# A change to a kernel

A Trainium2 kernel in raw Bass. Each change is traced through the code before it is run; then its result is given, and at the end why.

## The inputs

From the reference program:

~~~python
D_MODEL = 1024
BATCH = 1
SEQ = 512
DEPTH = 1
PLE_DIM = 256
ATTN_HEADS = 8
ATTN_HEAD_DIM = 64
ATTN_WIDTH = ATTN_HEADS * ATTN_HEAD_DIM
Q_BLOCK = 128
CONV_WIDTH = ATTN_WIDTH
CONV_K = 3
N_BRANCH = 2
PEER_HEADS = 8
PEER_NKEYS = 128
PEER_N_EXPERTS = PEER_NKEYS * PEER_NKEYS
PEER_QDIM = 256
PEER_HALF = PEER_QDIM // 2
PEER_TOPK = 16
TOKEN_CHUNK = 128
EPS = 1e-6
IN_SIZES = [ATTN_WIDTH, ATTN_WIDTH, ATTN_WIDTH, ATTN_HEADS,
            CONV_WIDTH, CONV_WIDTH, CONV_WIDTH, D_MODEL, D_MODEL]
IN_TOTAL = sum(IN_SIZES)
IN_SPLITS = np.cumsum(IN_SIZES)[:-1].tolist()
kernel_name = "fox_shortconv_peer_hybrid"
_drawn_inputs = setup_inputs
def setup_inputs(seed: int = 0) -> dict:
    key = jax.random.key(seed)
    ks = jax.random.split(key, 20)
    D = D_MODEL
    f32 = jnp.float32
    nrm = lambda k, shape, s: jax.random.normal(k, shape, f32) * s
    return {
        "x": nrm(ks[0], (BATCH, SEQ, D), 1.0),
        "p": nrm(ks[1], (DEPTH, BATCH, SEQ, PLE_DIM), 1.0),
        "g_mix": 1.0 + nrm(ks[2], (DEPTH, D), 0.02),
        "w_in": nrm(ks[3], (DEPTH, D, IN_TOTAL), D ** -0.5),
        "b_f": jax.random.uniform(ks[4], (DEPTH, ATTN_HEADS), f32, 1.0, 6.0),
        "conv_w": nrm(ks[5], (DEPTH, CONV_K, CONV_WIDTH), CONV_K ** -0.5),
        "w_branch": nrm(ks[6], (DEPTH, N_BRANCH, ATTN_WIDTH, D), ATTN_WIDTH ** -0.5),
        "w_out": nrm(ks[7], (DEPTH, D, D), D ** -0.5),
        "g_ffn": 1.0 + nrm(ks[8], (DEPTH, D), 0.02),
        "w_peer_q": nrm(ks[9], (DEPTH, D, PEER_HEADS, PEER_QDIM), D ** -0.5),
        "peer_k1": nrm(ks[10], (DEPTH, PEER_HEADS, PEER_NKEYS, PEER_HALF), PEER_HALF ** -0.5),
        "peer_k2": nrm(ks[11], (DEPTH, PEER_HEADS, PEER_NKEYS, PEER_HALF), PEER_HALF ** -0.5),
        "peer_u": nrm(ks[12], (DEPTH, PEER_N_EXPERTS, D), D ** -0.5),
        "peer_v": nrm(ks[13], (DEPTH, PEER_N_EXPERTS, D), PEER_HEADS ** -0.5),
        "g_ple": 1.0 + nrm(ks[14], (DEPTH, D), 0.02),
        "w_ple_gate": nrm(ks[15], (DEPTH, D, D), D ** -0.5),
        "w_ple_proj": nrm(ks[16], (DEPTH, PLE_DIM, D), PLE_DIM ** -0.5),
        "g_final": 1.0 + nrm(ks[17], (D,), 0.02),
    }
def setup_inputs(seed=0):
    import zlib
    import numpy as np
    out = dict(_drawn_inputs(seed))
    spreads = {}
    factors = {'g_ple': 42.925, 'g_final': 8.249}
    for name, (base, spread) in spreads.items():
        noise = np.random.default_rng([zlib.crc32(name.encode()), seed]).standard_normal(out[name].shape)
        drawn = base * np.exp(spread * noise) if base else spread * noise
        out[name] = __import__('jax').numpy.asarray(drawn.astype(out[name].dtype))
    for name, factor in factors.items():
        out[name] = (out[name] * factor).astype(out[name].dtype)
    return out
~~~

## The kernel

This version passes the check below. Parts that the changes do not touch are left out, as marked.

~~~python
from contextlib import ExitStack
import concourse.bass as bass
from concourse import mybir
F32 = mybir.dt.float32
F32R = mybir.dt.float32r
BF16 = mybir.dt.bfloat16
U32 = mybir.dt.uint32
ALU = mybir.AluOpType
ACT = mybir.ActivationFunctionType
AX = mybir.AxisListType
P = 128
T = 512
TT = T // P
D = 1024
DC = D // P
HEADS = 8
PAIRS = HEADS // 2
HD = 64
CW = 512
CC = CW // P
TAPS = 3
PH = 8
NK = 128
TOPK = 16
HK = PH * TOPK
CAND = TOPK * TOPK
PLE = 256
EPS = 1e-6
MASKED = -3.0e38
UW = 1024
U_V = 0
U_MIX = U_V + 4
N_MIX = 5 * PAIRS
U_MERGE = U_MIX + N_MIX
N_MERGE = 3 * DC
U_OUT = U_MERGE + N_MERGE
U_PQ = U_OUT + DC
N_PQ = 2 * PH
U_DENSE = U_PQ + N_PQ
GB = 4
GROUPS = NK // GB
ROUTE_U = 32
GATE_U = 16
EARLY = (ROUTE_U + GATE_U * TT) // GB
U_GATE = U_DENSE + ROUTE_U
U_S0 = U_GATE + GATE_U * TT
U_V0 = U_S0 + GB
U_SV = U_V0 + GB * EARLY
U_PLE = U_DENSE + 2 * NK
N_UNITS = U_PLE + DC + 2
RAW = 4
SL = 8
MIX = ["q", "k"]
for _i in range(PAIRS):
    MIX += ["C", "x"] + (["q", "k"] if _i < PAIRS - 1 else []) + ["B"]
PAIR_CHUNKS = [36, 36, 40, 32]
def pair_share(pair, s):
    start, n = sum(PAIR_CHUNKS[:pair]), PAIR_CHUNKS[pair]
    return range(start + n * s // (2 * TT), start + n * (s + 1) // (2 * TT))
GT = 32
CH = T // GT
HB = 8
QUAD = 4
EXP_AT = (7, 13, 18, 23)
CHOSEN_AT = (9, 15, 21, 28)
def peer_block_kernel(nc, xT, pT, stream, w_f, b_f, conv_w, gains, keysT, gate_dram, gelu_dram, outT):
    ctx = ExitStack()
    with ctx:
        def sb(name, shape, dt, where=ctx):
            return where.enter_context(nc.sbuf_tensor(name, shape, dt))
        def sem(name):
            return ctx.enter_context(nc.semaphore(name))
        x = sb("x", [P, DC, T], F32)
# ... lines 74 to 83 left out
        iota_nk = sb("iota_nk", [P, NK], F32)
# ... lines 85 to 129 left out
        i1T = sb("i1T", [P, T], F32, rt)
        i2T = sb("i2T", [P, T], F32, rt)
        gT = sb("gT", [P, T], F32, rt)
        gT_h = sb("gT_h", [P, T], F32R, rt)
        gT_l = sb("gT_l", [P, T], F32R, rt)
# ... lines 135 to 142 left out
        top = sb("top", [P, PH, TOPK], F32, rs)
        topj = sb("topj", [P, PH, TOPK], U32, rs)
        rank = sb("rank", [P, 2, HK], U32, rs)
        rankb = sb("rankb", [P, 2, HK], BF16, rs)
        onehot = sb("onehot", [P, HK, TOPK], BF16, rs)
        gsum = sb("gsum", [P, 2, PH], F32, rs)
        chosen = sb("chosen", [P, 2, 3, HK], F32, rs)
        rs.close()
        gs = ExitStack()
        hot = sb("hot", [P, 2, 3, HB, NK], F32R, gs)
        stage = sb("stage", [P, 2, NK, GT], F32, gs)
        gs.close()
        rt.close()
        ex = ExitStack()
        gate = sb("gate", [P, 2, CH, GB, GT], F32, ex)
        gelu_in = sb("gelu_in", [P, 2, GB, T], F32, ex)
        wt = sb("wt", [P, 2, T], F32, ex)
        act_h = sb("act_h", [P, 2, GB, T], F32R, ex)
        act_l = sb("act_l", [P, 2, GB, T], F32R, ex)
# ... lines 162 to 172 left out
        psum = [ctx.enter_context(nc.psum_tensor(f"bank{b}", [P, T], F32)) for b in range(8)]
# ... lines 174 to 216 left out
        pq_out = sem("pq_out")
        sc_ready = sem("sc_ready")
        sc_out = sem("sc_out")
        top_ready = sem("top_ready")
        gexp = sem("gexp")
        chosen_ready = sem("chosen_ready")
        chT_ready = sem("chT_ready")
        chT_out = sem("chT_out")
        hot_ready = sem("hot_ready")
        sc_used = sem("sc_used")
        hot_own = sem("hot_own")
        quad_done = sem("quad_done")
        quad_out = sem("quad_out")
        stage_out = [sem(f"stage_out{i}") for i in range(2)]
        gelu_out = [sem(f"gelu_out{i}") for i in range(4)]
        early_done = sem("early_done")
        gelu_back = [sem(f"gelu_back{i}") for i in range(2)]
        gate_in = [sem(f"gate_in{i}") for i in range(2)]
        gelu_done = sem("gelu_done")
        wcopy = sem("wcopy")
# ... lines 237 to 249 left out
        def by_act(m):
            return sum(k in "qkC" for k in MIX[:m])
        def by_dve(m):
            return sum(k in "xB" for k in MIX[:m])
        def wait_mix_out(eng, m):
            if MIX[m] in "qkC":
                eng.wait_ge(mix_act, by_act(m) + 1)
            else:
                eng.wait_ge(mix_dve, by_dve(m) + 1)
        @block.sync
        def _(sp):
# ... lines 261 to 266 left out
            with sp.Fori(1, N_UNITS // SL) as i:
                for u in range(SL):
                    sp.wait_ge(lo_done, SL * i + (u - RAW + 1))
                    sp.dma_start(raw[:, u % RAW, :],
                                 stream[bass.ds(SL * i + u, 1)].rearrange("o p w -> p (o w)")).then_inc(raw_in[u % RAW], 16)
            for n in range(N_UNITS // SL * SL, N_UNITS):
                sp.wait_ge(lo_done, n - RAW + 1)
# ... lines 274 to 279 left out
        def _(pool):
            nc.gpsimd.memset(mean_w[:], 1.0 / D).then_inc(consts, 1)
            nc.gpsimd.memset(ones[:], 1.0).then_inc(consts, 1)
            nc.gpsimd.memset(eps[:], EPS).then_inc(consts, 1)
            nc.gpsimd.memset(ident[:], 0.0).then_inc(consts, 1)
            nc.gpsimd.memset(tri[:], 1.0).then_inc(consts, 1)
            nc.gpsimd.memset(mask[:], 0.0).then_inc(consts, 1)
            pool.wait_ge(consts, 6)
            nc.gpsimd.affine_select(out=ident[:], in_=ident[:], compare_op=ALU.not_equal, fill=1.0, base=0,
                                    pattern=[[-1, P]], channel_multiplier=1).then_inc(consts2, 1)
# ... lines 290 to 292 left out
                                    pattern=[[-1, P]], channel_multiplier=1).then_inc(consts2, 1)
            nc.gpsimd.iota(iota_nk[:], pattern=[[1, NK]], base=0, channel_multiplier=0,
                           allow_small_or_imprecise_dtypes=True).then_inc(consts2, 1)
            nc.gpsimd.iota(iota_k[:], pattern=[[1, TOPK]], base=0, channel_multiplier=0,
                           allow_small_or_imprecise_dtypes=True).then_inc(consts2, 1)
            def low(u, unit):
                pool.wait_ge(hi_done, unit + 1)
                nc.gpsimd.tensor_tensor(wl[:, u, :], raw[:, u % RAW, :], wh[:, u, :].bitcast(F32),
                                        ALU.subtract).then_inc(lo_done, 1)
            for u in range(SL):
                low(u, u)
            with pool.Fori(1, N_UNITS // SL) as i:
                for u in range(SL):
                    low(u, SL * i + u)
            for n in range(N_UNITS // SL * SL, N_UNITS):
                low(n % SL, n)
        @block.tensor
        def _(pe):
            def three(out, ah, al, bh, bl, start, stop):
                nc.tensor.matmul(out, ah, bh, start=start, stop=False)
                nc.tensor.matmul(out, ah, bl, start=False, stop=False)
                return nc.tensor.matmul(out, al, bh, start=False, stop=stop)
            def w(part, n, c):
                return part[:, n % SL, c * P:(c + 1) * P]
            def project(n, bank, c0=0, c1=DC):
                for c in range(c0, c1):
                    if c == 0:
                        pe.wait_ge(lo_done, n + 1)
                    last = three(psum[bank][:], w(wh, n, c), w(wl, n, c), hh[:, c, :], hl[:, c, :], c == 0, c == DC - 1)
                if c1 == DC:
                    last.then_inc(unit_used, 1)
                return last
            def project_pair(n, bank, chunks_ready, before):
                pe.wait_ge(lo_done, n + 2)
                for c in range(DC):
                    pe.wait_ge(chunks_ready, before + c + 1)
                    for k in range(2):
                        last = three(psum[bank + k][:], w(wh, n + k, c), w(wl, n + k, c), hh[:, c, :], hl[:, c, :],
                                     c == 0, c == DC - 1)
                        if c == DC - 1:
                            last.then_inc(unit_used, 1)
            def norm_sums(k):
                pe.wait_ge(sq_used, DC * (k + 1))
                for tt in range(TT):
                    last = nc.tensor.matmul(psum[6][:, tt:tt + 1], rstd[:, tt * P:(tt + 1) * P], mean_w[:], start=True, stop=True)
                last.then_inc(sum_ready, 1)
                for tt in range(TT):
                    cols = slice(tt * P, (tt + 1) * P)
                    pe.wait_ge(diag_ready, TT * k + tt + 1)
                    last = nc.tensor.matmul(psum[7][:, cols], ones[:], rstd[:, cols], start=True, stop=True)
                last.then_inc(row_ready, 1)
# ... lines 344 to 368 left out
            def rows(e):
                return slice(0, HD + 2) if e == 0 else slice(0, P)
            def transposes(g):
                e, qi = (g // TT) % 2, g % TT
                pe.wait_ge(probs_ready, g + 1)
                if g >= 1:
                    pe.wait_ge(pT_out, g)
                for kj in range(qi + 1):
                    last = nc.tensor.transpose(psum[5][:, kj * P:(kj + 1) * P], probs[g % 3][:, kj * P:(kj + 1) * P], ident[:])
                last.then_inc(pT_ready, 1)
            def values(g):
                pair, e, qi = g // (2 * TT), (g // TT) % 2, g % TT
                pe.wait_ge(pT_out, g + 1)
                if g % (2 * TT) == 0 and pair >= 2:
                    pe.wait_ge(pair_out, pair - 1)
                head = 2 * pair + e
                for kj in range(qi + 1):
                    last = nc.tensor.matmul(psum[6 + pair % 2][HD * e:HD * (e + 1), qi * P:(qi + 1) * P],
                                            v_sb[:, kj, head * HD:(head + 1) * HD], probsT[:, kj * P:(kj + 1) * P],
                                            start=kj == 0, stop=kj == qi)
                last.then_inc(pv_done, 1)
# ... lines 390 to 443 left out
            def score(n):
                pe.wait_ge(pq_out, n + 1)
                if n == 0:
                    pe.wait_ge(keys_in, 16)
                if n >= 2:
                    pe.wait_ge(sc_out, n - 1)
                for tt in range(TT):
                    last = nc.tensor.matmul(psum[2 + n % 2][:, tt * NK:(tt + 1) * NK], qT[:, n % 2, tt * P:(tt + 1) * P],
                                            keys[:, n, :], start=True, stop=True)
                last.then_inc(sc_ready, 1)
# ... lines 454 to 460 left out
            score(N_PQ - 1)
            def block_scores(slot, lo_needed, bank, c0=0, c1=DC):
                for c in range(c0, c1):
                    if c == 0:
                        pe.wait_ge(lo_done, lo_needed)
                    cols = slice(c * P, (c + 1) * P)
                    last = three(psum[bank][:], wh[:, slot, cols], wl[:, slot, cols], hh[:, c, :], hl[:, c, :],
                                 c == 0, c == DC - 1)
                if c1 == DC:
                    last.then_inc(unit_used, 1)
            def chosen_transposed(tt):
                for k in range(3):
                    pe.wait_ge(chosen_ready, 3 * tt + k + 1)
                    nc.tensor.transpose(psum[4 + k][:, tt * P:(tt + 1) * P], chosen[:, tt % 2, k, :], ident[:]).then_inc(chT_ready, 1)
            pe.wait_ge(sc_out, N_PQ)
            for u in range(ROUTE_U):
                for tt in range(TT):
                    if CHOSEN_AT[tt] == u:
                        chosen_transposed(tt)
                if u < 2:
                    pe.wait_ge(pq_out, N_PQ)
                else:
                    pe.wait_ge(early_done, u - 1)
                block_scores(u % SL, U_DENSE + u + 1, u % 2)
            for tt in range(TT):
                if CHOSEN_AT[tt] == ROUTE_U:
                    chosen_transposed(tt)
            quads, share = P // QUAD, GATE_U * DC * QUAD // P
            def gates_of(i, first):
                for q in range(quads):
                    if not (first and q < 4):
                        pe.wait_ge(quad_out, quads * i + (q - 3))
                    batch = q * QUAD // HB
                    pe.wait_ge(hot_ready, P // HB * i + (batch + 1))
                    u, c0 = q * share // DC, q * share % DC
                    if c0 == 0:
                        pe.wait_ge(early_done, GATE_U * i + (ROUTE_U + u - 1))
                        pe.wait_ge(lo_done, U_GATE + GATE_U * i + (u + 1))
                    slot = (U_GATE + u) % SL
                    for n in range(3 * share):
                        c, which = c0 + n // 3, n % 3
                        cols = slice(c * P, (c + 1) * P)
                        last = nc.tensor.matmul(psum[u % 2][:], (wl if which == 2 else wh)[:, slot, cols],
                                                (hl if which == 1 else hh)[:, c, :],
                                                start=c == 0 and which == 0, stop=c == DC - 1 and which == 2)
                        if n < 2 * QUAD:
                            k, part = n // 2, n % 2
                            tok = q * QUAD % HB + k
                            small = nc.tensor.matmul(psum[2 + q % 4][:, k * NK:(k + 1) * NK], hot[:, batch % 2, 0, tok, :],
                                                     hot[:, batch % 2, 1 + part, tok, :], start=part == 0, stop=part == 1)
                            if n == 2 * QUAD - 1:
                                small.then_inc(quad_done, 1)
                    if c0 + share == DC:
                        last.then_inc(unit_used, 1)
            pe.wait_ge(chT_out, 3)
            gates_of(0, True)
            with pe.Fori(1, TT) as i:
                gates_of(i, False)
            def scores_of(first_slot, unit0, blocks_before):
                for j in range(GB):
                    if blocks_before is not None:
                        pe.wait_ge(w_done, blocks_before + (j + 1))
                    block_scores(first_slot + j, unit0 + (j + 1), j)
            def values_of(first_slot, unit0, parity, blocks, outs_before):
                pe.wait_ge(lo_done, unit0 + GB)
                pe.wait_ge(wsplit, blocks)
                for dc in range(DC):
                    if outs_before is not None or dc >= 4:
                        pe.wait_ge(o_out, (0 if outs_before is None else outs_before) + (dc - 3))
                    for j in range(GB):
                        last = three(psum[4 + dc % 4][:], wh[:, first_slot + j, dc * P:(dc + 1) * P],
# ... lines 532 to 535 left out
                    if dc < DC - 1:
                        last.then_inc(o_ready, 1)
            pe.wait_ge(quad_out, T // QUAD)
            pe.wait_ge(early_done, GB * EARLY)
            scores_of(U_S0 % SL, U_S0, None)
# ... lines 541 to 545 left out
            def turn_of(g, q, i):
                unit0 = U_SV + 2 * GB * (g + q - EARLY - 1)
                scores_of(U_SV % SL, unit0 + 16 * i, GB * (g + q - 1) + 8 * i)
                values_of((U_SV + GB) % SL, unit0 + GB + 16 * i, (g + q - 1) % 2, GB * (g + q) + 8 * i,
                          DC * (g + q - 1) + 16 * i)
# ... lines 551 to 554 left out
            values_of((U_PLE - GB) % SL, U_PLE - GB, (GROUPS - 1) % 2, NK, DC * (GROUPS - 1))
            pe.wait_ge(w_done, NK)
            pe.wait_ge(pp_split, 4)
            for half in range(2):
# ... lines 559 to 577 left out
        def _(act):
            for dst, src in ((gain, gains), (wf, w_f), (bfb, b_f), (convw, conv_w)):
                act.dma_start(dst[:], src).then_inc(const_in, 16)
            def high(n, turn=None):
                act.wait_ge(raw_in[n % RAW], 16 * (n // RAW + 1) if turn is None else turn)
                nc.scalar.activation(wh[:, n % SL, :], raw[:, n % RAW, :], ACT.Copy).then_inc(hi_done, 1)
            def next_high(n, i=None):
                if i is None:
                    if n + SL < N_UNITS:
                        act.wait_ge(unit_used, n + 1)
                        high(n + SL)
                else:
                    step, i = i
                    act.wait_ge(unit_used, step * i + (n + 1))
                    high(n + SL, 16 * step // RAW * i + 16 * ((n + SL) // RAW + 1))
            def square(k, sqb, c):
                if c >= 2:
                    act.wait_ge(sq_used, DC * k + c - 1)
                nc.scalar.activation(sqb[:, c % 2, :], x[:, c, :], ACT.Square).then_inc(sq_ready, 1)
            def root(k):
                act.wait_ge(sum_ready, k + 1)
                nc.scalar.activation(factor[:], psum[6][:, 0:TT], ACT.Sqrt, bias=eps[:]).then_inc(std_ready, 1)
            def norm(k, hfb, highs=()):
                root(k)
                for c in range(DC):
                    act.wait_ge(hf_ready, DC * k + c + 1)
                    nc.scalar.activation(hh[:, c, :], hfb[:, c % 2, :], ACT.Copy).then_inc(hh_ready, 1)
                    for after, n in highs:
                        if after == c:
                            high(n)
# ... lines 608 to 625 left out
            def gate_rows(pair):
                if pair == 0:
                    act.wait_ge(cum_out, 2)
                if pair >= 2:
                    act.wait_ge(logits_ready, 2 * TT * (pair - 1))
                for e, (rq, rk) in enumerate(((HD, HD + 1), (0, 1))):
                    h = 2 * pair + e
                    act.dma_start(qa[rq:rq + 1, pair % 2, e, :], cum[h:h + 1, :]).then_inc(aug_in[pair % 2], 16)
                    act.dma_start(ka[rk:rk + 1, pair % 2, e, :], ncum[h:h + 1, :]).then_inc(aug_in[pair % 2], 16)
# ... lines 635 to 659 left out
            def probs_out(g):
                act.wait_ge(pT_ready, g + 1)
                if g >= 1:
                    act.wait_ge(pv_done, g)
                qi = g % TT
                nc.scalar.activation(probsT[:, 0:(qi + 1) * P], psum[5][:, 0:(qi + 1) * P], ACT.Copy).then_inc(pT_out, 1)
# ... lines 666 to 687 left out
            for dc in range(DC):
                b = 4 * (dc % 2)
                for k, buf in enumerate((sig_a, sig_c)):
# ... lines 691 to 693 left out
                    elif dc == 0:
                        act.wait_ge(pv_done, 2 * TT * PAIRS)
                        act.wait_ge(mix_dve, by_dve(len(MIX)))
                    nc.scalar.activation(buf[:, dc % 2, :], psum[b + k][:], ACT.Sigmoid).then_inc(sig_done, 1)
                    next_high(U_MERGE + 3 * dc + k)
                next_high(U_MERGE + 3 * dc + 2)
            for c in range(DC):
                if c == 0:
                    act.wait_ge(unit_used, U_OUT)
                act.wait_ge(mg_out, c + 1)
                nc.scalar.activation(hh[:, c, :], merged[:, c, :], ACT.Copy).then_inc(mh_ready, 1)
            act.dma_start(keys[:], keysT).then_inc(keys_in, 16)
            for c in range(DC):
# ... lines 707 to 710 left out
            def score_out(n):
                act.wait_ge(sc_ready, n + 1)
                if n >= 2:
                    act.wait_ge(sc_used, n - 1)
                nc.scalar.activation(scores[:, n % 2], psum[2 + n % 2][:].rearrange("p (t n) -> p t n", t=TT),
                                     ACT.Copy).then_inc(sc_out, 1)
            for n in range(N_PQ):
                act.wait_ge(unit_used, U_PQ + n + 1)
                if n >= 2:
                    act.wait_ge(sc_ready, n - 1)
                nc.scalar.activation(qT[:, n % 2, :], psum[n % 2][:], ACT.Copy).then_inc(pq_out, 1)
                next_high(U_PQ + n)
                if n >= 1:
                    score_out(n - 1)
            score_out(N_PQ - 1)
            def early_gelu(bank, buf, used, before):
                act.wait_ge(unit_used, used)
                if before is not None:
                    act.wait_ge(gelu_out[buf], before)
                nc.scalar.activation(gout[:, buf, :], psum[bank][:], ACT.Gelu).then_inc(early_done, 1)
            def store_gelu(buf, done, block):
                act.wait_ge(early_done, done)
                act.dma_start(gelu_dram[block], gout[:, buf, :]).then_inc(gelu_out[buf], 16)
            for u in range(ROUTE_U):
                for tt in range(TT):
                    if EXP_AT[tt] == u:
                        act.wait_ge(top_ready, tt + 1)
                        nc.scalar.activation(top[:], top[:], ACT.Exp).then_inc(gexp, 1)
                early_gelu(u % 2, u % 4, U_DENSE + u + 1, 16 * (u // 4) if u >= 4 else None)
                next_high(U_DENSE + u)
                store_gelu(u % 4, u + 1, u)
            quads = P // QUAD
            def gates_of(i, first):
                for q in range(quads):
                    chunk, k = divmod(q, GT // QUAD)
                    act.wait_ge(quad_done, quads * i + (q + 1))
                    if k == 0 and not (first and chunk < 2):
                        act.wait_ge(stage_out[chunk % 2], 32 * i + 16 * (chunk // 2))
                    nc.scalar.activation(stage[:, chunk % 2, :, QUAD * k:QUAD * (k + 1)].rearrange("p a t -> p t a"),
                                         psum[2 + q % 4][:].rearrange("p (t a) -> p t a", t=QUAD), ACT.Copy).then_inc(quad_out, 1)
                    if q % (quads // GATE_U) == quads // GATE_U - 1:
                        u = q // (quads // GATE_U)
                        early_gelu(u % 2, u % 4, U_GATE + GATE_U * i + (u + 1),
                                   16 * (ROUTE_U // 4) + 16 * (GATE_U // 4) * i + 16 * (u // 4))
                        if first:
                            next_high(U_GATE + u)
                        else:
                            next_high(U_GATE + u, (GATE_U, i))
                        store_gelu(u % 4, GATE_U * i + (ROUTE_U + u + 1),
                                   ROUTE_U + u if first else bass.ds(GATE_U * i + (ROUTE_U + u), 1))
                    if k == GT // QUAD - 1:
                        act.wait_ge(quad_out, quads * i + (q + 1))
                        dst = gate_dram[chunk] if first else gate_dram[bass.ds((P // GT) * i + chunk, 1)].rearrange("o b a t -> (o b) a t")
                        act.dma_start(dst, stage[:, chunk % 2]).then_inc(stage_out[chunk % 2], 16)
            gates_of(0, True)
            with act.Fori(1, TT) as i:
                gates_of(i, False)
            for par in range(2):
                act.wait_ge(stage_out[par], 16 * (CH // 2))
            for buf in range(4):
                act.wait_ge(gelu_out[buf], 16 * (GB * EARLY // 4))
            def load_gates(parity, blocks):
                act.dma_start(gate[:, parity], gate_dram[:, :, blocks, :].rearrange("c b a t -> b c a t")).then_inc(gate_in[parity], 16)
            def load_gelus(parity, blocks):
                act.dma_start(gelu_in[:, parity], gelu_dram[blocks].rearrange("a b t -> b a t")).then_inc(gelu_back[parity], 16)
            def gelus(unit0, i=None):
                for j in range(GB):
                    act.wait_ge(unit_used, unit0 + (j + 1) if i is None else 16 * i + (unit0 + (j + 1)))
                    nc.scalar.activation(psum[j][:], psum[j][:], ACT.Gelu).then_inc(gelu_done, 1)
                    next_high(unit0 + j, None if i is None else (16, i))
            def highs_after(unit0, i=None):
                for j in range(GB):
                    next_high(unit0 + j, None if i is None else (16, i))
# ... lines 784 to 799 left out
            def turn_of(g, q, i):
                unit0 = U_SV + 2 * GB * (g + q - EARLY - 1)
                gelus(unit0, i)
                if i is None:
                    act.wait_ge(w_done, GB * g)
                    load_gates((g + 1) % 2, slice(GB * (g + 1), GB * (g + 2)))
                else:
                    act.wait_ge(w_done, GB * (g + q) + 8 * i)
                    load_gates((g + q + 1) % 2, bass.ds(GB * (g + q + 1) + 8 * i, GB))
                highs_after(unit0 + GB, i)
# ... lines 810 to 813 left out
            for g in (GROUPS - 2, GROUPS - 1):
# ... lines 815 to 819 left out
                highs_after(unit0 + GB)
            act.wait_ge(w_done, NK)
            act.dma_start(pt[:], pT).then_inc(p_in, 16)
            for c in range(DC):
# ... lines 824 to 841 left out
        def _(dve):
            chain = [0]
            def mark(ins):
                chain[0] += 1
                ins.then_inc(dve_own, 1)
            def link(ins):
                mark(ins)
                dve.wait_ge(dve_own, chain[0])
            def add_square(k, sqb, c):
                dve.wait_ge(sq_ready, DC * k + c + 1)
                if c == 0:
                    nc.vector.tensor_copy(rstd[:], sqb[:, 0, :]).then_inc(sq_used, 1)
                else:
                    dve.wait_ge(sq_used, DC * k + c)
                    nc.vector.tensor_tensor(rstd[:], rstd[:], sqb[:, c % 2, :], ALU.add).then_inc(sq_used, 1)
# ... lines 857 to 921 left out
            def pair_done(pair):
                dve.wait_ge(pv_done, 2 * TT * (pair + 1))
                bank = psum[6 + pair % 2]
                link(nc.vector.tensor_copy(attn_h[:, pair, :], bank[:]))
                nc.vector.tensor_tensor(attn_l[:, pair, :], bank[:], attn_h[:, pair, :].bitcast(F32),
                                        ALU.subtract).then_inc(pair_out, 1)
# ... lines 928 to 948 left out
            for dc in range(DC):
# ... lines 950 to 953 left out
                link(nc.vector.tensor_tensor(sig_c[:, dc % 2, :], psum[b + 3][:], sig_c[:, dc % 2, :], ALU.mult))
                nc.vector.tensor_tensor(merged[:, dc, :], sig_a[:, dc % 2, :], sig_c[:, dc % 2, :], ALU.add).then_inc(mg_out, 1)
            for c in range(DC):
                dve.wait_ge(mg_out, c + 1)
                dve.wait_ge(mh_ready, c + 1)
                nc.vector.tensor_tensor(hl[:, c, :], merged[:, c, :], hh[:, c, :].bitcast(F32), ALU.subtract).then_inc(ml_ready, 1)
            for dc in range(DC):
                dve.wait_ge(unit_used, U_OUT + dc + 1)
                nc.vector.tensor_tensor(x[:, dc, :], psum[dc % 4][:], x[:, dc, :], ALU.add).then_inc(wo_out, 1)
                if dc >= 1:
                    add_square(1, sq1, dc - 1)
# ... lines 965 to 985 left out
            for tt in range(TT):
# ... lines 987 to 1001 left out
                for side in range(2):
# ... lines 1003 to 1009 left out
                    link(nc.vector.tensor_tensor(hot4, hot4, ii[:, :, side, :].unsqueeze(2).to_broadcast([P, PH, TOPK, TOPK]),
                                                 ALU.mult))
                    nc.vector.tensor_reduce(chosen[:, tt % 2, side, :], onehot[:], AX.X, ALU.add).then_inc(chosen_ready, 1)
                dve.wait_ge(gexp, tt + 1)
                link(nc.vector.tensor_reduce(gsum[:, 0, :], top[:], AX.X, ALU.add))
                link(nc.vector.reciprocal(gsum[:, 0, :], gsum[:, 0, :]))
                nc.vector.tensor_tensor(chosen[:, tt % 2, 2, :].rearrange("p (h k) -> p h k", h=PH), top[:],
                                        gsum[:, 0, :].unsqueeze(2).to_broadcast([P, PH, TOPK]),
                                        ALU.mult).then_inc(chosen_ready, 1)
            dve.wait_ge(chT_ready, 3 * TT)
            nc.vector.tensor_copy(i1T[:], psum[4][:]).then_inc(chT_out, 1)
            nc.vector.tensor_copy(i2T[:], psum[5][:]).then_inc(chT_out, 1)
            nc.vector.tensor_copy(gT[:], psum[6][:]).then_inc(chT_out, 1)
            dve.wait_ge(chT_out, 3)
            link(nc.vector.tensor_copy(gT_h[:], gT[:]))
            link(nc.vector.tensor_tensor(gT_l[:], gT[:], gT_h[:].bitcast(F32), ALU.subtract))
            def one_hots(buf, batch, first):
                if not first:
                    dve.wait_ge(quad_done, HB // QUAD * batch - HB // QUAD)
                at = slice(HB * batch, HB * batch + HB) if first else bass.ds(HB * batch, HB)
                keys_b = iota_nk[:].unsqueeze(1).to_broadcast([P, HB, NK])
                first_key = hot[:, buf, 2].bitcast(F32)
                nc.vector.tensor_tensor(hot[:, buf, 2], keys_b, i1T[:, at].unsqueeze(2).to_broadcast([P, HB, NK]),
                                        ALU.is_equal).then_inc(hot_own, 1)
                nc.vector.tensor_tensor(hot[:, buf, 0], keys_b, i2T[:, at].unsqueeze(2).to_broadcast([P, HB, NK]), ALU.is_equal)
                dve.wait_ge(hot_own, 2 * batch + 1)
                nc.vector.tensor_tensor(hot[:, buf, 1], first_key,
                                        gT_h[:, at].bitcast(F32).unsqueeze(2).to_broadcast([P, HB, NK]), ALU.mult).then_inc(hot_own, 1)
                dve.wait_ge(hot_own, 2 * batch + 2)
                nc.vector.tensor_tensor(hot[:, buf, 2], first_key,
                                        gT_l[:, at].bitcast(F32).unsqueeze(2).to_broadcast([P, HB, NK]), ALU.mult).then_inc(hot_ready, 1)
            for k in range(2):
                one_hots(k, k, True)
            with dve.Fori(1, T // HB // 2) as i:
                for k in range(2):
                    one_hots(k, 2 * i + k, False)
            def weigh(parity, blocks, gate_turn, early_turn, buffer_free):
                for j in range(GB):
                    if early_turn is None:
                        dve.wait_ge(gelu_done, blocks + (j + 1 - GB * EARLY))
                        gelu = psum[j][:]
                    else:
                        gelu = gelu_in[:, parity, j, :]
                    if j == 0:
                        dve.wait_ge(gate_in[parity], gate_turn)
                        if early_turn is not None:
                            dve.wait_ge(gelu_back[parity], early_turn)
                        if buffer_free is not None:
                            dve.wait_ge(unit_used, buffer_free)
                    nc.vector.tensor_tensor(wt[:, j % 2, :].rearrange("p (c t) -> p c t", c=CH),
                                            gelu.rearrange("p (c t) -> p c t", c=CH), gate[:, parity, :, j, :],
                                            ALU.mult).then_inc(w_done, 1)
                    dve.wait_ge(w_done, blocks + (j + 1))
                    nc.vector.tensor_copy(act_h[:, parity, j, :], wt[:, j % 2, :]).then_inc(wcopy, 1)
                    dve.wait_ge(wcopy, blocks + (j + 1))
                    nc.vector.tensor_tensor(act_l[:, parity, j, :], wt[:, j % 2, :], act_h[:, parity, j, :].bitcast(F32),
                                            ALU.subtract).then_inc(wsplit, 1)
            def add_values(outs, unit0, squares=False):
                for dc in range(DC):
                    if dc < DC - 1:
                        dve.wait_ge(o_ready, outs + (dc + 1))
                    else:
                        dve.wait_ge(unit_used, unit0 + GB)
                    nc.vector.tensor_tensor(x[:, dc, :], psum[4 + dc % 4][:], x[:, dc, :], ALU.add).then_inc(o_out, 1)
                    if squares and dc >= 1:
                        add_square(2, sq2, dc - 1)
            SENT = DC - 1
# ... lines 1077 to 1087 left out
            def turn_of(g, q, i):
                unit0 = U_SV + 2 * GB * (g + q - EARLY - 1)
                weigh((g + q) % 2, GB * (g + q) + 8 * i, 16 * ((g + q) // 2 + 1) + 16 * i, None, None)
                add_values(SENT * (g + q - 1) + 2 * SENT * i, unit0 + GB + 16 * i)
# ... lines 1092 to 1103 left out
            for dc in range(DC):
                dve.wait_ge(ple_sig, dc + 1)
                link(nc.vector.tensor_tensor(upd[:, dc % 2, :], psum[2 + dc % 4][:], sg[:, dc % 2, :], ALU.mult))
                nc.vector.tensor_tensor(x[:, dc, :], x[:, dc, :], upd[:, dc % 2, :], ALU.add).then_inc(ple_out, 1)
                if dc >= 1:
                    add_square(3, sq2, dc - 1)
# ... lines 1110 to 1112 left out
    def tiles(w):
        k, n = w.shape
        return w.reshape(k // P, P, n // P, P).transpose(2, 1, 0, 3).reshape(n // P, P, -1)
    q, k, v, _, B, C, xc, ga, gc = np.split(w_in, np.cumsum([CW, CW, CW, HEADS, CW, CW, CW, D]), axis=1)
    vt = v.reshape(4, 2, P, CW).transpose(0, 2, 1, 3).reshape(4, P, UW)
    parts = {n: tiles(a) for n, a in (("q", q), ("k", k), ("C", C), ("x", xc), ("B", B))}
    at = dict.fromkeys(parts, 0)
# ... lines 1120 to 1139 left out
    for half in range(2):
        units += [emb[half]] + list(gate[4 * half:4 * half + 4])
    return np.stack(units)
def kernel(**inputs):
# ... lines 1144 to 1161 left out
    args = {n: nc.dram_tensor(n, v.shape, mybir.dt.from_np(v.dtype), kind="ExternalInput").ap() for n, v in arrays.items()}
    gate_dram = nc.dram_tensor("gate_dram", (CH, P, NK, GT), F32, kind="Internal").ap()
    gelu_dram = nc.dram_tensor("gelu_dram", (GB * EARLY, P, T), F32, kind="Internal").ap()
    outT = nc.dram_tensor("outT", (DC, P, T), F32, kind="ExternalOutput").ap()
# ... lines 1166 to 1169 left out
~~~

## The check

Each version is built for the chip and then run in the instruction-level simulator with its race detector on. The run must end, and the outputs must be finite and agree with the reference within bounds. A version can fail by a data race, a semaphore race, a deadlock, NaN or inf, wrong values, a read of memory that it has not written, or a refusal by the build. The simulator fills memory that was never written with NaN and refuses most reads of bytes that still belong to an earlier tile.

## Change 1, to the kernel above

~~~diff
--- before.py
+++ after.py
@@ -59,8 +59,10 @@
     return range(start + n * s // (2 * TT), start + n * (s + 1) // (2 * TT))
 GT = 32
 CH = T // GT
-HB = 8
 QUAD = 4
+QUADS = P // QUAD
+HOTS = 4
+LATER = [(QUADS - q - 1) % 3 for q in range(3)]
 EXP_AT = (7, 13, 18, 23)
 CHOSEN_AT = (9, 15, 21, 28)
 def peer_block_kernel(nc, xT, pT, stream, w_f, b_f, conv_w, gains, keysT, gate_dram, gelu_dram, outT):
@@ -149,7 +151,8 @@
         chosen = sb("chosen", [P, 2, 3, HK], F32, rs)
         rs.close()
         gs = ExitStack()
-        hot = sb("hot", [P, 2, 3, HB, NK], F32R, gs)
+        hot2 = sb("hot2", [P, HOTS, QUAD, NK], F32R, gs)
+        hot1 = sb("hot1", [P, HOTS, QUAD, 2, NK], F32R, gs)
         stage = sb("stage", [P, 2, NK, GT], F32, gs)
         gs.close()
         rt.close()
@@ -223,8 +226,10 @@
         chT_ready = sem("chT_ready")
         chT_out = sem("chT_out")
         hot_ready = sem("hot_ready")
+        equal_ready = sem("equal_ready")
+        high_out = sem("high_out")
+        high_ready = sem("high_ready")
         sc_used = sem("sc_used")
-        hot_own = sem("hot_own")
         quad_done = sem("quad_done")
         quad_out = sem("quad_out")
         stage_out = [sem(f"stage_out{i}") for i in range(2)]
@@ -299,9 +304,30 @@
                 pool.wait_ge(hi_done, unit + 1)
                 nc.gpsimd.tensor_tensor(wl[:, u, :], raw[:, u % RAW, :], wh[:, u, :].bitcast(F32),
                                         ALU.subtract).then_inc(lo_done, 1)
+            def low_gates(buf, quad):
+                pool.wait_ge(high_ready, quad + 1)
+                at = slice(QUAD * quad, QUAD * quad + QUAD) if isinstance(quad, int) else bass.ds(QUAD * quad, QUAD)
+                equal = hot1[:, buf, :, 1, :]
+                nc.gpsimd.tensor_tensor(equal, equal.bitcast(F32), gT_l[:, at].bitcast(F32).unsqueeze(2).to_broadcast([P, QUAD, NK]),
+                                        ALU.mult).then_inc(hot_ready, 1)
             for u in range(SL):
                 low(u, u)
-            with pool.Fori(1, N_UNITS // SL) as i:
+            with pool.Fori(1, U_GATE // SL + 1) as i:
+                for u in range(SL):
+                    low(u, SL * i + u)
+            def gates_and_units(i, last):
+                for u in range(SL):
+                    if not (last and u == SL - 1):
+                        for k in range(2):
+                            low_gates((2 * u + 2 + k) % HOTS, 2 * SL * i + (2 * u + 2 + k))
+                    low(u, SL * i + (U_GATE + SL + u))
+            for k in range(2):
+                low_gates(k, k)
+            turns = TT * QUADS // (2 * SL)
+            with pool.Fori(0, turns - 1) as i:
+                gates_and_units(i, False)
+            gates_and_units(turns - 1, True)
+            with pool.Fori(U_GATE // SL + turns + 1, N_UNITS // SL) as i:
                 for u in range(SL):
                     low(u, SL * i + u)
             for n in range(N_UNITS // SL * SL, N_UNITS):
@@ -485,13 +511,14 @@
             for tt in range(TT):
                 if CHOSEN_AT[tt] == ROUTE_U:
                     chosen_transposed(tt)
-            quads, share = P // QUAD, GATE_U * DC * QUAD // P
+            share = GATE_U * DC // QUADS
             def gates_of(i, first):
-                for q in range(quads):
-                    if not (first and q < 4):
-                        pe.wait_ge(quad_out, quads * i + (q - 3))
-                    batch = q * QUAD // HB
-                    pe.wait_ge(hot_ready, P // HB * i + (batch + 1))
+                for q in range(QUADS):
+                    if q >= 3:
+                        pe.wait_ge(quad_out, QUADS * i + (q - 2))
+                    elif not first:
+                        pe.wait_ge(quad_out, QUADS * i - LATER[q])
+                    pe.wait_ge(hot_ready, QUADS * i + (q + 1))
                     u, c0 = q * share // DC, q * share % DC
                     if c0 == 0:
                         pe.wait_ge(early_done, GATE_U * i + (ROUTE_U + u - 1))
@@ -503,12 +530,12 @@
                         last = nc.tensor.matmul(psum[u % 2][:], (wl if which == 2 else wh)[:, slot, cols],
                                                 (hl if which == 1 else hh)[:, c, :],
                                                 start=c == 0 and which == 0, stop=c == DC - 1 and which == 2)
-                        if n < 2 * QUAD:
-                            k, part = n // 2, n % 2
-                            tok = q * QUAD % HB + k
-                            small = nc.tensor.matmul(psum[2 + q % 4][:, k * NK:(k + 1) * NK], hot[:, batch % 2, 0, tok, :],
-                                                     hot[:, batch % 2, 1 + part, tok, :], start=part == 0, stop=part == 1)
-                            if n == 2 * QUAD - 1:
+                        if n % 2 == 1 and n < 2 * QUAD:
+                            k = n // 2
+                            bank = psum[2 + 2 * (q % 3) + k // 2]
+                            small = nc.tensor.matmul(bank[:, k % 2 * 2 * NK:(k % 2 + 1) * 2 * NK], hot2[:, q % HOTS, k, :],
+                                                     hot1[:, q % HOTS, k].rearrange("p s n -> p (s n)"), start=True, stop=True)
+                            if k == QUAD - 1:
                                 small.then_inc(quad_done, 1)
                     if c0 + share == DC:
                         last.then_inc(unit_used, 1)
@@ -739,17 +766,20 @@
                 early_gelu(u % 2, u % 4, U_DENSE + u + 1, 16 * (u // 4) if u >= 4 else None)
                 next_high(U_DENSE + u)
                 store_gelu(u % 4, u + 1, u)
-            quads = P // QUAD
             def gates_of(i, first):
-                for q in range(quads):
+                for q in range(QUADS):
                     chunk, k = divmod(q, GT // QUAD)
-                    act.wait_ge(quad_done, quads * i + (q + 1))
+                    act.wait_ge(quad_done, QUADS * i + (q + 1))
                     if k == 0 and not (first and chunk < 2):
                         act.wait_ge(stage_out[chunk % 2], 32 * i + 16 * (chunk // 2))
-                    nc.scalar.activation(stage[:, chunk % 2, :, QUAD * k:QUAD * (k + 1)].rearrange("p a t -> p t a"),
-                                         psum[2 + q % 4][:].rearrange("p (t a) -> p t a", t=QUAD), ACT.Copy).then_inc(quad_out, 1)
-                    if q % (quads // GATE_U) == quads // GATE_U - 1:
-                        u = q // (quads // GATE_U)
+                    for half in range(2):
+                        parts = psum[2 + 2 * (q % 3) + half][:].rearrange("p (t s a) -> p t s a", t=2, s=2)
+                        at = QUAD * k + 2 * half
+                        out = nc.scalar.activation(stage[:, chunk % 2, :, at:at + 2].rearrange("p a t -> p t a"),
+                                                   parts[:, :, 0, :], ACT.Copy)
+                    out.then_inc(high_out, 1)
+                    if q % (QUADS // GATE_U) == QUADS // GATE_U - 1:
+                        u = q // (QUADS // GATE_U)
                         early_gelu(u % 2, u % 4, U_GATE + GATE_U * i + (u + 1),
                                    16 * (ROUTE_U // 4) + 16 * (GATE_U // 4) * i + 16 * (u // 4))
                         if first:
@@ -759,7 +789,7 @@
                         store_gelu(u % 4, GATE_U * i + (ROUTE_U + u + 1),
                                    ROUTE_U + u if first else bass.ds(GATE_U * i + (ROUTE_U + u), 1))
                     if k == GT // QUAD - 1:
-                        act.wait_ge(quad_out, quads * i + (q + 1))
+                        act.wait_ge(quad_out, QUADS * i + (q + 1))
                         dst = gate_dram[chunk] if first else gate_dram[bass.ds((P // GT) * i + chunk, 1)].rearrange("o b a t -> (o b) a t")
                         act.dma_start(dst, stage[:, chunk % 2]).then_inc(stage_out[chunk % 2], 16)
             gates_of(0, True)
@@ -1023,26 +1053,37 @@
             dve.wait_ge(chT_out, 3)
             link(nc.vector.tensor_copy(gT_h[:], gT[:]))
             link(nc.vector.tensor_tensor(gT_l[:], gT[:], gT_h[:].bitcast(F32), ALU.subtract))
-            def one_hots(buf, batch, first):
-                if not first:
-                    dve.wait_ge(quad_done, HB // QUAD * batch - HB // QUAD)
-                at = slice(HB * batch, HB * batch + HB) if first else bass.ds(HB * batch, HB)
-                keys_b = iota_nk[:].unsqueeze(1).to_broadcast([P, HB, NK])
-                first_key = hot[:, buf, 2].bitcast(F32)
-                nc.vector.tensor_tensor(hot[:, buf, 2], keys_b, i1T[:, at].unsqueeze(2).to_broadcast([P, HB, NK]),
-                                        ALU.is_equal).then_inc(hot_own, 1)
-                nc.vector.tensor_tensor(hot[:, buf, 0], keys_b, i2T[:, at].unsqueeze(2).to_broadcast([P, HB, NK]), ALU.is_equal)
-                dve.wait_ge(hot_own, 2 * batch + 1)
-                nc.vector.tensor_tensor(hot[:, buf, 1], first_key,
-                                        gT_h[:, at].bitcast(F32).unsqueeze(2).to_broadcast([P, HB, NK]), ALU.mult).then_inc(hot_own, 1)
-                dve.wait_ge(hot_own, 2 * batch + 2)
-                nc.vector.tensor_tensor(hot[:, buf, 2], first_key,
-                                        gT_l[:, at].bitcast(F32).unsqueeze(2).to_broadcast([P, HB, NK]), ALU.mult).then_inc(hot_ready, 1)
-            for k in range(2):
-                one_hots(k, k, True)
-            with dve.Fori(1, T // HB // 2) as i:
-                for k in range(2):
-                    one_hots(k, 2 * i + k, False)
+            def one_hots(buf, quad):
+                at = slice(QUAD * quad, QUAD * quad + QUAD) if isinstance(quad, int) else bass.ds(QUAD * quad, QUAD)
+                keys_q = iota_nk[:].unsqueeze(1).to_broadcast([P, QUAD, NK])
+                equal = hot1[:, buf, :, 1, :]
+                nc.vector.tensor_tensor(equal, keys_q, i1T[:, at].unsqueeze(2).to_broadcast([P, QUAD, NK]),
+                                        ALU.is_equal).then_inc(equal_ready, 1)
+                nc.vector.tensor_tensor(hot2[:, buf], keys_q, i2T[:, at].unsqueeze(2).to_broadcast([P, QUAD, NK]),
+                                        ALU.is_equal)
+                dve.wait_ge(equal_ready, quad + 1)
+                nc.vector.tensor_tensor(hot1[:, buf, :, 0, :], equal.bitcast(F32),
+                                        gT_h[:, at].bitcast(F32).unsqueeze(2).to_broadcast([P, QUAD, NK]),
+                                        ALU.mult).then_inc(high_ready, 1)
+            def gates_of(i, first, last):
+                for q in range(QUADS):
+                    chunk, k = divmod(q, GT // QUAD)
+                    dve.wait_ge(quad_done, QUADS * i + (q + 1))
+                    if not (last and q >= QUADS - HOTS):
+                        one_hots(q % HOTS, QUADS * i + (q + HOTS))
+                    dve.wait_ge(high_out, QUADS * i + (q + 1))
+                    for half in range(2):
+                        parts = psum[2 + 2 * (q % 3) + half][:].rearrange("p (t s a) -> p t s a", t=2, s=2)
+                        at = QUAD * k + 2 * half
+                        sums = stage[:, chunk % 2, :, at:at + 2].rearrange("p a t -> p t a")
+                        out = nc.vector.tensor_tensor(sums, parts[:, :, 1, :], sums, ALU.add)
+                    out.then_inc(quad_out, 1)
+            for k in range(HOTS):
+                one_hots(k, k)
+            gates_of(0, True, False)
+            with dve.Fori(1, TT - 1) as i:
+                gates_of(i, False, False)
+            gates_of(TT - 1, False, True)
             def weigh(parity, blocks, gate_turn, early_turn, buffer_free):
                 for j in range(GB):
                     if early_turn is None:
~~~

### Trace

1. Hunks in order.
 - Constants: `HB` goes; `QUADS = 32`, `HOTS = 4`, `LATER = [(31-q)%3]` = [1, 0, 2].
 - SBUF: `hot` [2,3,8,128] becomes `hot2` [4,4,128] and `hot1` [4,4,2,128].
 - Semaphores: `equal_ready`, `high_out`, `high_ready` added; `hot_own` removed.
 - GpSimd: `low_gates` added, and the unit loop split in three.
 - TensorE: waits on `quad_out` and `hot_ready`; one 256-wide matmul per token; banks 2+2(q%3) and the next.
 - ScalarE: copies the s=0 half to `stage`, increments `high_out`.
 - VectorE: per-quad one-hots; adds the s=1 half into `stage`, increments `quad_out`.

2. Space. Old `hot`: 2·3·8·128·4 = 24576 bytes per partition. New: `hot2` 8192 plus `hot1` 16384 = 24576. Growth is nil, so no sum is needed. Three semaphores come and one goes.

3. GpSimd unit count. U_MIX=4, N_MIX=20, U_MERGE=24, N_MERGE=24, U_OUT=48, U_PQ=56, U_DENSE=72, U_GATE=104, U_S0=168, U_PLE=72+256=328, N_UNITS=338. Prologue units 0–7. `Fori(1, 104//8+1=14)`: i=1..13 gives units 8–111. `turns` = 4·32/16 = 8; `gates_and_units` i=0..7 gives 8i+112+u, that is 112–175. The last loop starts at 13+8+1=22, unit 176, and ends at 42, so 335; the tail takes 336–337. Slots: unit%8 equals u throughout, and `raw` uses u%4. Every unit is covered once.

4. GpSimd quads. Quads 0, 1 first, then 16i+2u+2+k: i=0 gives 2..17; i=7, u=6 gives 112+14+k = 126, 127; u=7 is skipped. The buffer is (2u+2+k)%4, and 16i is a multiple of 4. All 128 quads occur once, in order, so `hot_ready` reaches quad+1.

5. Can GpSimd's order deadlock? Unit n in slot n%8 needs `hi_done` n+1; ScalarE issues `high(n)` after `unit_used` n-7. Before quads 0, 1 GpSimd completes units to 111. ScalarE's `high(111)` follows `unit_used` 104, the end of the routing phase. At u=31 ScalarE does `next_high(103)`, giving `high(111)`. TensorE passes routing without `hot_ready`, so this closes. Routing includes `chosen_transposed`, CHOSEN_AT ≤ 28, which needs VectorE only.
 Gating: TensorE gate unit g (104+g) covers quads 2g, 2g+1. GpSimd does quads 2g+2, 2g+3 and then unit 112+g, whose high follows `unit_used` of 104+g. That unit needs quads 2g, 2g+1, already made. The next quads 2g+4, 2g+5 come after low of unit 112+g. TensorE meanwhile has 2g+2, 2g+3. No cycle here. The `lo_done` requirement for unit 104+g is met in advance, up to 111 at g=7; at g=8 it needs unit 112, made after gate unit 0. Closed.

6. VectorE cycle. `gates_of` q waits `quad_done` q+1, makes one-hots for quad q+4, then waits `high_out` q+1 and adds. TensorE at quad q needs `hot_ready` q+1, whose one-hots were made at VectorE step q-4, and `quad_out` q-2 (quad q-3 added). VectorE step q-3 needs `quad_done` q-2, already past. GpSimd quad q+2 before low of unit 112+q/2 needs `high_ready` q+3, made at VectorE step q-1, or q for q+3 (step q-1 makes q+3; step q-2 makes q+2). Those steps need only `quad_done` up to q. No loop.

7. ScalarE order: at q it waits `quad_done` q+1, copies, and at odd q runs `early_gelu` waiting `unit_used` U_GATE+u+1. At k=7 it waits `quad_out` q+1: VectorE adds after `high_out` q+1, which ScalarE has already issued. VectorE's one-hots at that step wait on nothing from ScalarE. Closed.

8. TensorE `quad_out` indices. Banks by q%3; with i=0, q=3 waits 1: quad 0. For i≥1, q=0 uses bank pair 0; the last earlier q with q%3=0 is 30, so 32i-1 adds must be done (quads up to 30 of the prior trip): `LATER[0]`=1 agrees. q=1: 31%3=1, needs 32i. q=2: 29, needs 32i-2. All agree. Is every `quad_out` increment after both engines' reads? VectorE adds after `high_out`, so yes. The two halves on VectorE: only the second carries `quad_out`; likewise ScalarE's second carries `high_out`.

9. Does that increment cover the first half? The PSUM page of the Trainium skill says ScalarE and VectorE queues are strict FIFO, and the vector page states that an un-held next op may start before the earlier one empties, but nothing there has a later short op complete ahead of an earlier equal one. The replaced code did likewise with `hot[:, buf, 0]`, without its own increment, covered by later increments on the same engine. In-order completion of same-engine ops covers these.

10. PSUM conflicts. Banks 2..7 hold the quads; banks 4–6 held transposes of chosen, and TensorE waits `chT_out` 3 before `gates_of`. Bank 7 and banks 2, 3 were last read in earlier phases: score copies finished by `sc_out` N_PQ. ScalarE copy and VectorE add on a bank: the add waits `high_out` for the same quad. ScalarE's next copy is in another bank pair. TensorE's next write to that pair waits `quad_out`. After the phase: `pe.wait_ge(quad_out, T // QUAD)` = 128, all adds.

11. Accumulation bits. Each small matmul is `start=True, stop=True`, writing 256 columns; two per bank. The second clears the bits of the bank, not data, and nothing accumulates. The PSUM page says so. Output 256 fp32 fits half a bank: k%2·256. Read layout `(t s a)`, t=2, s=2, a=128: token, part, key. `hot1` [QUAD, 2, NK] at k flattens s then n: agrees.

12. Which part is which? hot1[...,0,:] = equal·gT_h; hot1[...,1,:] = equal, then times gT_l in place by GpSimd after `high_ready` quad+1. Sum of s=0 and s=1 gives the gate as before. VectorE's read of `equal` precedes `high_ready`; its `equal` write precedes by `equal_ready`. `hot2` is written between, and `high_ready` on a later VectorE op covers it. GpSimd reads gT_l: written with `link` before the first one-hots, so ordered through `high_ready`. A matmul reads after `hot_ready`, which implies all. GpSimd's in-place operand is the same element range; each Q7 core keeps its partitions.

13. Reuse of hot buffers: one-hots for q+4 in buffer q%4 wait `quad_done` q+1, on the last of quad q's matmuls; MATMULs complete in order. GpSimd's earlier write to that buffer finished before TensorE's read. Closed.

14. First touch of `hot1`/`hot2`/`stage`. They overlay the closed `rs` region (`top`, `chosen`, `onehot`). VectorE reads of `onehot` are covered by `chosen_ready`; `chosen` is read by TensorE transposes, awaited by `chT_ready` 3·TT; ScalarE's Exp on `top` is covered by `gexp`. GpSimd touches it after VectorE. ScalarE's stage writes follow `quad_done`. `wl`/`raw` lie elsewhere.

15. `stage` reuse: ScalarE waits `stage_out` at k==0 before copying the first quad of a chunk; VectorE adds after `high_out`. The DMA waits `quad_out` q+1, so all 8 quads are added. Values per chunk: 32i+16(chunk//2), with chunk 2 at i=0 needing 16. Right. `quad_out` waits on ScalarE at its maximum: only later quads could raise it, and that is a ≥ wait on one engine's increments.

16. Could `quad_out`, read at q+1, be bumped by anything else? Only VectorE increments it; `high_out` only ScalarE; `hot_ready` only GpSimd. No mixed producers.

17. Loop constants: TensorE `share` = 16·8//32 = 4, so n runs to 11, odd n<8 gives k=0..3. `small` with k==3 at n=7. `q%HOTS` for i≥1: 32 is a multiple of 4. VectorE `Fori(1, 3)` then an immediate `gates_of(3)`; i·32+(q+4) ends at 127 with `last and q>=28` skipped. `high_out` and `quad_done` reach 128.

18. Register-valued handling: `isinstance(quad, int)` chooses `bass.ds(QUAD*quad, QUAD)`. In `low`, `SL*i + (U_GATE+SL+u)` only feeds waits. For `i=turns-1` all values are ints. AP ranks: `equal` is [P,4,128], strided 256; broadcast [P,4,128]; ScalarE output [P,2,128] against `parts[:, :, 0, :]`. F32R outputs come from VectorE and GpSimd as before (`wl` is also F32R by GpSimd). The unit `equal` F32R is written as 0 or 1.0 and rewritten as 0 or gT_l rounded.

19. Moving width: 256 of the 512 allowed, one bank. VectorE's add has one PSUM input and one SBUF input, which the PSUM page allows. The add is in place at element-identical addresses.

20. Forecast: every new hand-over has a matching count. The riskiest access is TensorE rewriting a bank pair on the wrap of `gates_of`; `pe.wait_ge(quad_out, QUADS * i - LATER[q])` closes it with 32i-1, 32i, 32i-2. A pass is expected; the remaining doubt is a same-engine completion detail or a builder rule.

Verdict before the run: it passes the check (chance of passing: 83 in 100).

### Result

The version passed the check.

## Why change 1 passed

A near version was refused by the build:

~~~text
AssertionError: tensor_tensor on nc.gpsimd: is_equal with in0 dt.float32, in1 dt.float32 and out dt.float32r has no Pool-engine datapath: with a floating-point out the Pool engine runs only pow, or add, subtract and mult on floating-point inputs (neuron-cc: NCC_IBIR766 "the Pool engine only supports pow/add/subtract/mult for float TensorTensor", or NCC_IXCG966 / NCC_IXCG083 when in0 is a 32- or 64-bit integer); use nc.vector.tensor_tensor
  line 1198, in kernel: peer_block_kernel(nc, gate_dram=gate_dram, gelu_dram=gelu_dram, outT=outT, **args)
  line 283, in peer_block_kernel: @block.gpsimd
  line 319, in _: second_keys(u % 2, u, u < 2)
[cut]
~~~

From that version to this one (the hunks that bear on the fault; 7 others are left out):

~~~diff
--- before.py
+++ after.py
@@ -304,24 +305,28 @@
                 nc.gpsimd.tensor_tensor(wl[:, u, :], raw[:, u % RAW, :], wh[:, u, :].bitcast(F32),
                                         ALU.subtract).then_inc(lo_done, 1)
-            def second_keys(buf, batch, first):
-                if not first:
-                    pool.wait_ge(quad_done, HB // QUAD * batch - HB // QUAD)
-                at = slice(HB * batch, HB * batch + HB) if isinstance(batch, int) else bass.ds(HB * batch, HB)
-                nc.gpsimd.tensor_tensor(hot2[:, buf], iota_nk[:].unsqueeze(1).to_broadcast([P, HB, NK]),
-                                        i2T[:, at].unsqueeze(2).to_broadcast([P, HB, NK]), ALU.is_equal).then_inc(hot2_ready, 1)
+            def low_gates(buf, quad):
+                pool.wait_ge(high_ready, quad + 1)
+                at = slice(QUAD * quad, QUAD * quad + QUAD) if isinstance(quad, int) else bass.ds(QUAD * quad, QUAD)
+                equal = hot1[:, buf, :, 1, :]
+                nc.gpsimd.tensor_tensor(equal, equal.bitcast(F32), gT_l[:, at].bitcast(F32).unsqueeze(2).to_broadcast([P, QUAD, NK]),
+                                        ALU.mult).then_inc(hot_ready, 1)
             for u in range(SL):
                 low(u, u)
-            with pool.Fori(1, U_GATE // SL) as i:
+            with pool.Fori(1, U_GATE // SL + 1) as i:
                 for u in range(SL):
                     low(u, SL * i + u)
-            pool.wait_ge(chT_out, 2)
-            for u in range(SL):
-                second_keys(u % 2, u, u < 2)
-                low(u, U_GATE + u)
-            with pool.Fori(1, T // HB // SL) as i:
+            def gates_and_units(i, last):
                 for u in range(SL):
-                    second_keys(u % 2, SL * i + u, False)
-                    low(u, SL * i + (U_GATE + u))
-            with pool.Fori((U_GATE + T // HB) // SL, N_UNITS // SL) as i:
+                    if not (last and u == SL - 1):
+                        for k in range(2):
+                            low_gates((2 * u + 2 + k) % HOTS, 2 * SL * i + (2 * u + 2 + k))
+                    low(u, SL * i + (U_GATE + SL + u))
+            for k in range(2):
+                low_gates(k, k)
+            turns = TT * QUADS // (2 * SL)
+            with pool.Fori(0, turns - 1) as i:
+                gates_and_units(i, False)
+            gates_and_units(turns - 1, True)
+            with pool.Fori(U_GATE // SL + turns + 1, N_UNITS // SL) as i:
                 for u in range(SL):
                     low(u, SL * i + u)
@@ -1044,31 +1054,30 @@
             link(nc.vector.tensor_copy(gT_h[:], gT[:]))
             link(nc.vector.tensor_tensor(gT_l[:], gT[:], gT_h[:].bitcast(F32), ALU.subtract))
-            def one_hots(buf, batch):
-                at = slice(HB * batch, HB * batch + HB) if isinstance(batch, int) else bass.ds(HB * batch, HB)
+            def one_hots(buf, quad):
+                at = slice(QUAD * quad, QUAD * quad + QUAD) if isinstance(quad, int) else bass.ds(QUAD * quad, QUAD)
+                keys_q = iota_nk[:].unsqueeze(1).to_broadcast([P, QUAD, NK])
                 equal = hot1[:, buf, :, 1, :]
-                nc.vector.tensor_tensor(equal, iota_nk[:].unsqueeze(1).to_broadcast([P, HB, NK]),
-                                        i1T[:, at].unsqueeze(2).to_broadcast([P, HB, NK]), ALU.is_equal).then_inc(hot_own, 1)
-                dve.wait_ge(hot_own, 2 * batch + 1)
+                nc.vector.tensor_tensor(equal, keys_q, i1T[:, at].unsqueeze(2).to_broadcast([P, QUAD, NK]),
+                                        ALU.is_equal).then_inc(equal_ready, 1)
+                nc.vector.tensor_tensor(hot2[:, buf], keys_q, i2T[:, at].unsqueeze(2).to_broadcast([P, QUAD, NK]),
+                                        ALU.is_equal)
+                dve.wait_ge(equal_ready, quad + 1)
                 nc.vector.tensor_tensor(hot1[:, buf, :, 0, :], equal.bitcast(F32),
-                                        gT_h[:, at].bitcast(F32).unsqueeze(2).to_broadcast([P, HB, NK]), ALU.mult).then_inc(hot_own, 1)
-                dve.wait_ge(hot_own, 2 * batch + 2)
-                nc.vector.tensor_tensor(equal, equal.bitcast(F32),
-                                        gT_l[:, at].bitcast(F32).unsqueeze(2).to_broadcast([P, HB, NK]), ALU.mult).then_inc(hot_ready, 1)
+                                        gT_h[:, at].bitcast(F32).unsqueeze(2).to_broadcast([P, QUAD, NK]),
+                                        ALU.mult).then_inc(high_ready, 1)
             def gates_of(i, first, last):
-                for batch in range(BATCHES):
-                    for q in (2 * batch, 2 * batch + 1):
-                        chunk, k = divmod(q, GT // QUAD)
-                        dve.wait_ge(quad_done, P // QUAD * i + (q + 1))
-                        if k == 0 and not (first and chunk < 2):
-                            dve.wait_ge(stage_out[chunk % 2], 32 * i + 16 * (chunk // 2))
-                        for half in range(2):
-                            sums = psum[2 + 2 * (q % 3) + half][:].rearrange("p (t s a) -> p t s a", t=2, s=2)
-                            at = QUAD * k + 2 * half
-                            out = nc.vector.tensor_tensor(stage[:, chunk % 2, :, at:at + 2].rearrange("p a t -> p t a"),
-                                                          sums[:, :, 0, :], sums[:, :, 1, :], ALU.add)
-                        out.then_inc(quad_out, 1)
-                    if not (last and batch >= BATCHES - 2):
-                        one_hots(batch % 2, BATCHES * i + (batch + 2))
-            for k in range(2):
+                for q in range(QUADS):
+                    chunk, k = divmod(q, GT // QUAD)
+                    dve.wait_ge(quad_done, QUADS * i + (q + 1))
+                    if not (last and q >= QUADS - HOTS):
+                        one_hots(q % HOTS, QUADS * i + (q + HOTS))
+                    dve.wait_ge(high_out, QUADS * i + (q + 1))
+                    for half in range(2):
+                        parts = psum[2 + 2 * (q % 3) + half][:].rearrange("p (t s a) -> p t s a", t=2, s=2)
+                        at = QUAD * k + 2 * half
+                        sums = stage[:, chunk % 2, :, at:at + 2].rearrange("p a t -> p t a")
+                        out = nc.vector.tensor_tensor(sums, parts[:, :, 1, :], sums, ALU.add)
+                    out.then_inc(quad_out, 1)
+            for k in range(HOTS):
                 one_hots(k, k)
             gates_of(0, True, False)
~~~

The easiest place to break is the new GpSimd work on the F32R one-hots. The message gives the deciding rule: with a floating-point out, Pool runs only pow, or add, subtract and mult on floating-point inputs.

The near version's `second_keys` called `nc.gpsimd.tensor_tensor` with `ALU.is_equal`, float32 inputs and `hot2` as float32r out. The build refused it in `second_keys(u % 2, u, u < 2)`. Here both comparisons are `nc.vector.tensor_tensor` calls in `one_hots`. GpSimd's `low_gates` does only `ALU.mult`, on `equal.bitcast(F32)` and `gT_l[:, at].bitcast(F32)`, which the rule allows.

The split stays ordered: `pool.wait_ge(high_ready, quad + 1)` follows VectorE's read of `equal`, and TensorE waits on `hot_ready`, which only GpSimd raises, once per quad.

The near version also added `sums[:, :, 0, :]` and `sums[:, :, 1, :]`, both from PSUM. The PSUM skill page says that the second such input reads as zeros on the chip. The message stops earlier, so that effect is not run. This version copies one half to `stage` on ScalarE and adds with one PSUM input.

The trace in hindsight. The forecast was right. Steps 4 to 8 close the counts and step 19 closes the single PSUM input. Step 18 covers GpSimd's F32R output by comparison with `wl` and never tests which operations Pool allows.

Step 5: "which needs VectorE only" is false: the third `chosen` part waits `dve.wait_ge(gexp, tt + 1)`, ScalarE's Exp.

Step 6: "made at VectorE step q-1, or q for q+3" is false: quads q+2 and q+3 come at steps q-2 and q-1, as its bracket says. "Those steps need only `quad_done` up to q" is false: step q-2's `high_out` wait, for q-1, comes first.

Steps 10 (bank 7) and 14 (overlay) rest partly on left-out lines. The pass settles the builder-rule doubt; same-engine completion on the chip stays not run.

To carry over. When a change moves a tensor_tensor to GpSimd with a floating-point out, check the ALU operation itself: the build's message allows only pow, or add, subtract and mult on floating-point inputs, so a comparison is refused.
